# A change to a kernel

A Trainium2 kernel in Tile. Each change is traced through the code before it is run; then its result is given, and at the end why.

## The reference

~~~python
import jax, jax.numpy as jnp
from jax import lax
import numpy as np
D_MODEL = 2048
BATCH = 1
SEQ = 256
DEPTH = 2
N_A_LAYERS = DEPTH // 2
N_B_LAYERS = DEPTH - N_A_LAYERS
CONV_WIDTH = 31
N_HEADS = 16
HEAD_DIM = D_MODEL // N_HEADS
D_FF = -(-(8 * D_MODEL) // (3 * 256)) * 256
BRANCHES = ((128, 1), (512, 4), (2048, 16))
BLOCK = 128
RMS_EPS = 1e-6
LN_EPS = 1e-5
kernel_name = "yoco_conformer_dilated_alibi"
def _rmsnorm(x, g):
    xf = x.astype(jnp.float32)
    y = xf * lax.rsqrt(jnp.mean(xf * xf, axis=-1, keepdims=True) + RMS_EPS)
    return (y * g.astype(jnp.float32)).astype(x.dtype)
def _layernorm(x, g, b):
    xf = x.astype(jnp.float32)
    mu = jnp.mean(xf, axis=-1, keepdims=True)
    var = jnp.mean(jnp.square(xf - mu), axis=-1, keepdims=True)
    y = (xf - mu) * lax.rsqrt(var + LN_EPS) * g.astype(jnp.float32) + b.astype(jnp.float32)
    return y.astype(x.dtype)
def _swiglu(h, w_gate, w_up, w_down):
    return (jax.nn.silu(h @ w_gate) * (h @ w_up)) @ w_down
def _conformer_conv(h, w1, b1, dw, dw_b, ln_g, ln_b, w2, b2):
    u = h @ w1 + b1
    a, gate = jnp.split(u, 2, axis=-1)
    u = a * jax.nn.sigmoid(gate)
    u = lax.conv_general_dilated(
        u, dw[:, None, :].astype(u.dtype), window_strides=(1,),
        padding=[(CONV_WIDTH - 1, 0)],
        dimension_numbers=("NWC", "WIO", "NWC"),
        feature_group_count=u.shape[-1]) + dw_b
    u = jax.nn.silu(_layernorm(u, ln_g, ln_b))
    return u @ w2 + b2
def _alibi_slopes():
    h = jnp.arange(1, N_HEADS + 1, dtype=jnp.float32)
    return jnp.exp2(-8.0 * h / N_HEADS)
def _residue_major(t, d):
    b, s, h, e = t.shape
    L = s // d
    return t.reshape(b, L, d, h, e).transpose(0, 2, 1, 3, 4), L
def _shared_branch_kv(k, v):
    out = []
    for window, d in BRANCHES:
        n_off = window // d
        kr, L = _residue_major(k, d)
        vr, _ = _residue_major(v, d)
        nb = -(-L // BLOCK)
        pad = ((0, 0), (0, 0), (n_off, nb * BLOCK - L), (0, 0), (0, 0))
        idx = jnp.arange(nb)[:, None] * BLOCK + jnp.arange(BLOCK + n_off)[None, :]
        out.append((jnp.pad(kr, pad)[:, :, idx], jnp.pad(vr, pad)[:, :, idx]))
    return out
def _dilated_attention(q, branch_kv):
    b, s, h, e = q.shape
    slopes = _alibi_slopes()
    scale = HEAD_DIM ** -0.5
    outs, lses = [], []
    for (window, d), (k_win, v_win) in zip(BRANCHES, branch_kv):
        n_off = window // d
        qr, L = _residue_major(q, d)
        nb = -(-L // BLOCK)
        qr = jnp.pad(qr, ((0, 0), (0, 0), (0, nb * BLOCK - L), (0, 0), (0, 0)))
        qr = qr.reshape(b, d, nb, BLOCK, h, e)
        scores = jnp.einsum("brnqhe,brnkhe->brnhqk", qr, k_win,
                            preferred_element_type=jnp.float32) * scale
        qi = jnp.arange(BLOCK)[:, None]
        kk = jnp.arange(BLOCK + n_off)[None, :]
        j = qi - kk + n_off
        key_idx = jnp.arange(nb)[:, None, None] * BLOCK + kk[None] - n_off
        valid = (j >= 0) & (j <= n_off) & (key_idx >= 0)
        bias = -slopes[:, None, None] * (d * j).astype(jnp.float32)
        logits = jnp.where(valid[None, None, :, None], scores + bias[None, None, None], -jnp.inf)
        m = jnp.max(logits, axis=-1, keepdims=True)
        p = jnp.exp(logits - m)
        den = jnp.sum(p, axis=-1, keepdims=True)
        o = jnp.einsum("brnhqk,brnkhe->brnqhe", p / den, v_win.astype(jnp.float32))
        lse = (m + jnp.log(den))[..., 0].transpose(0, 1, 2, 4, 3)
        o = o.reshape(b, d, nb * BLOCK, h, e)[:, :, :L].transpose(0, 2, 1, 3, 4).reshape(b, s, h, e)
        lse = lse.reshape(b, d, nb * BLOCK, h)[:, :, :L].transpose(0, 2, 1, 3).reshape(b, s, h)
        outs.append(o)
        lses.append(lse)
    w = jax.nn.softmax(jnp.stack(lses, axis=0), axis=0)
    return jnp.sum(w[..., None] * jnp.stack(outs, axis=0), axis=0)
def setup_inputs(seed: int = 0) -> dict:
    key = jax.random.key(seed)
    ks = jax.random.split(key, 24)
    D, F, W = D_MODEL, D_FF, CONV_WIDTH
    def dense(k, shape, fan_in):
        return jax.random.normal(k, shape, jnp.float32) * (fan_in ** -0.5)
    def gain(k, shape):
        return 1.0 + 0.02 * jax.random.normal(k, shape, jnp.float32)
    def bias(k, shape):
        return 0.02 * jax.random.normal(k, shape, jnp.float32)
    return {
        "x": jax.random.normal(ks[0], (BATCH, SEQ, D), jnp.float32),
        "a_norm_g": gain(ks[1], (N_A_LAYERS, D)),
        "conv_w1": dense(ks[2], (N_A_LAYERS, D, 2 * D), D),
        "conv_b1": bias(ks[3], (N_A_LAYERS, 2 * D)),
        "conv_dw": dense(ks[4], (N_A_LAYERS, W, D), W),
        "conv_dw_b": bias(ks[5], (N_A_LAYERS, D)),
        "conv_ln_g": gain(ks[6], (N_A_LAYERS, D)),
        "conv_ln_b": bias(ks[7], (N_A_LAYERS, D)),
        "conv_w2": dense(ks[8], (N_A_LAYERS, D, D), D),
        "conv_b2": bias(ks[9], (N_A_LAYERS, D)),
        "kv_norm_g": gain(ks[10], (D,)),
        "w_k": dense(ks[11], (D, D), D),
        "w_v": dense(ks[12], (D, D), D),
        "b_norm_g": gain(ks[13], (N_B_LAYERS, D)),
        "w_q": dense(ks[14], (N_B_LAYERS, D, D), D),
        "w_o": dense(ks[15], (N_B_LAYERS, D, D), D),
        "ffn_norm_g": gain(ks[16], (DEPTH, D)),
        "ffn_w_gate": dense(ks[17], (DEPTH, D, F), D),
        "ffn_w_up": dense(ks[18], (DEPTH, D, F), D),
        "ffn_w_down": dense(ks[19], (DEPTH, F, D), F),
        "final_norm_g": gain(ks[20], (D,)),
    }
def reference(x, a_norm_g, conv_w1, conv_b1, conv_dw, conv_dw_b, conv_ln_g, conv_ln_b,
              conv_w2, conv_b2, kv_norm_g, w_k, w_v, b_norm_g, w_q, w_o,
              ffn_norm_g, ffn_w_gate, ffn_w_up, ffn_w_down, final_norm_g):
    b, s, _ = x.shape
    h = x
    shared_kv = None
    for layer in range(DEPTH):
        if layer < N_A_LAYERS:
            a = layer
            h = h + _conformer_conv(_rmsnorm(h, a_norm_g[a]), conv_w1[a], conv_b1[a],
                                    conv_dw[a], conv_dw_b[a], conv_ln_g[a], conv_ln_b[a],
                                    conv_w2[a], conv_b2[a])
        else:
            if layer == N_A_LAYERS:
                kv_in = _rmsnorm(h, kv_norm_g)
                k = (kv_in @ w_k).reshape(b, s, N_HEADS, HEAD_DIM)
                v = (kv_in @ w_v).reshape(b, s, N_HEADS, HEAD_DIM)
                shared_kv = _shared_branch_kv(k, v)
            i = layer - N_A_LAYERS
            q = (_rmsnorm(h, b_norm_g[i]) @ w_q[i]).reshape(b, s, N_HEADS, HEAD_DIM)
            att = _dilated_attention(q, shared_kv).astype(h.dtype).reshape(b, s, D_MODEL)
            h = h + att @ w_o[i]
        h = h + _swiglu(_rmsnorm(h, ffn_norm_g[layer]), ffn_w_gate[layer],
                        ffn_w_up[layer], ffn_w_down[layer])
    return _rmsnorm(h, final_norm_g)
_drawn_inputs = setup_inputs
def setup_inputs(seed=0):
    import zlib
    import numpy as np
    out = dict(_drawn_inputs(seed))
    spreads = {}
    factors = {'a_norm_g': 3.868,
     'conv_b1': 3.753,
     'conv_ln_g': 3.528,
     'conv_ln_b': 4.124,
     'kv_norm_g': 7.289,
     'b_norm_g': 8.0,
     'ffn_norm_g': 3.105,
     'final_norm_g': 2.864}
    for name, (base, spread) in spreads.items():
        noise = np.random.default_rng([zlib.crc32(name.encode()), seed]).standard_normal(out[name].shape)
        drawn = base * np.exp(spread * noise) if base else spread * noise
        out[name] = __import__('jax').numpy.asarray(drawn.astype(out[name].dtype))
    for name, factor in factors.items():
        out[name] = (out[name] * factor).astype(out[name].dtype)
    return out
~~~

## The kernel

This version passes the check below. Parts that the changes do not touch are left out, as marked.

~~~python
from contextlib import ExitStack, contextmanager, nullcontext
import numpy as np
import concourse.bass as bass
import concourse.tile as tile
from concourse import mybir
from concourse._compat import with_exitstack
F32 = mybir.dt.float32
F32R = mybir.dt.float32r
AF = mybir.ActivationFunctionType
ALU = mybir.AluOpType
AX = mybir.AxisListType
PSUM = bass.MemoryType.PSUM
P = 128
D = 2048
S = 256
DT = D // P
F = 5632
FT = F // P
# ... lines 19 to 21 left out
RMS_EPS = 1e-6
LN_EPS = 1e-5
SCALE = P ** -0.5
SLOPES = [2.0 ** (-8.0 * (h + 1) / NH) for h in range(NH)]
BRANCHES = ((128, 1), (512, 4), (2048, 16))
GK, NB = 4, 256
GKV, NBV = 2, 512
RAW, AHEAD = 3, 2
NATIVE = 4
TAPS_OF = [(6, 0)] * 14 + [(6, 6), (3, 16)]
SUMS = 7
SUMS_X = 2 * SUMS
# ... lines 34 to 42 stand in the diff
SUMS_O, REST_O = 3, (0, 1)
ITEMS_2 = "nnnnnnnn", "nnSnSnSn"
SUMS_2, REST_2 = 3, (0, 1)
_VEC = {}
_NV = 0
for _n, _w in (("a_g", DT), ("b1", 2 * DT), ("dw", DT * TAPS), ("dw_b", DT), ("ln_g", DT), ("ln_b", DT),
               ("kv_g", DT), ("b_g", DT), ("f0_g", DT), ("f1_g", DT), ("eps", 2)):
    _VEC[_n] = _NV
    _NV += _w
C_ONES, C_ID, C_DIST, C_CNT = 0, P, 2 * P, 5 * P
_NC = 8 * P
def _constants():
    c = np.zeros((P, _NC), np.float32)
    c[:, C_ONES:C_ONES + P] = 1.0 / D
# ... lines 57 to 59 left out
    for i, (qo, ko) in enumerate(((0, 0), (P, 0), (P, P))):
# ... lines 61 to 73 left out
def trunk(ctx: ExitStack, tc: tile.TileContext, xT, xN, b2, vec, const, w1, w2, wk, wv, wq, wo, wg0, wu0, wd0, wg1, wu1, wd1, fing, out):
# ... lines 75 to 86 left out
    rp = ctx.enter_context(tc.tile_pool(name="rp", bufs=1))
    wp = ctx.enter_context(tc.tile_pool(name="wp", bufs=1))
    sp = ctx.enter_context(tc.tile_pool(name="sp", bufs=2))
# ... lines 90 to 100 left out
    class Joined:
        def __init__(self):
            self.parts = []
        def add(self, tile, n):
            first = sum(k for _, k in self.parts)
            self.parts.append((tile, n))
            return first
        def __getitem__(self, key):
            k = key[1]
            at = k.start if isinstance(k, slice) else k
            for tile, n in self.parts:
# ... lines 112 to 114 left out
            return tile[(key[0], slice(at, at + k.stop - k.start) if isinstance(k, slice) else at, *key[2:])]
    def new_x(pool, name, n=DT):
        return pool.tile([P, n, 2, S], F32R, name=name)
    def joined_x():
        x = Joined()
        x.add(new_x(rp, "x", SUMS_X), SUMS_X)
        x.add(new_x(rp, "xrest", DT - SUMS_X), DT - SUMS_X)
        return x
    blocks = []
    all_sums = []
    aside = set()
# ... lines 126 to 136 stand in the diff
        ahead = [next(plain) for _ in range(2)]
        aside.update(len(blocks) + k for k in outer)
        blocks.extend((*w, k, GKV) for w in ab for k in ahead)
        for item in items[2:len(items) - n_rest]:
# ... lines 141 to 147 stand in the diff
        rest = list(plain)
        assert len(rest) == n_rest and next(sums, None) is None
        blocks.extend((*w, k, GKV) for w in ab for k in rest)
    TURNS = ((0, 0), (1, 0), (0, 1), (1, 1), (0, 2), (0, 3), (1, 2), (1, 3))
    blocks.extend((w1, u, g, GK) for u, g in TURNS)
    for u in range(2, DT):
        plan(w1, u, DT)
    for pair, items in enumerate(ITEMS_2):
# ... lines 156 to 162 stand in the diff
            for pair, items in enumerate(ITEMS_V):
                plan_two((wv, 2 * pair), (wv, 2 * pair + 1), items, items.count("S"), 0)
            for w in (wk, wq):
                for u in range(DT // 2):
                    plan(w, u, DT)
            for pair, items in enumerate(ITEMS_O):
                plan_two((wo, 2 * pair), (wo, 2 * pair + 1), items, items.count("S"), REST_O[pair])
    ready = []
    used = [0]
    conv_pool = []
    places = []
    last_split = {}
    first_w2 = [3]
    on_pool = []
    @contextmanager
    def in_order(eng):
        with tc.issue_after(last_split[eng]) if eng in last_split else nullcontext():
# ... lines 180 to 193 stand in the diff
        def low(hi, lo, raw):
            with in_order("POOL") as made:
                made.append(nc.gpsimd.tensor_tensor(out=lo, in0=raw, in1=hi.bitcast(F32), op=ALU.subtract))
            tc.add_manual_dep(made[-1].ins, (anchor.pop() if anchor else last_split["DVE"]).name,
                              mybir.DependencyInfo(mybir.DependencyClass.Sync, mybir.DependencyReason.DATA), reason="beside")
        while waiting:
            low(*waiting.pop())
    def split(hi, lo, raw, here=True):
        with in_order("ACT") as made:
            made.append(nc.scalar.copy(hi, raw))
        if not here:
            waiting.append((hi, lo, raw))
            if anchor:
                beside()
            return
        with in_order("DVE") as made:
# ... lines 210 to 216 stand in the diff
        if q == 0:
            split(hi, lo, four[:, 0:4:3, :])
            less(t13, four[:, 1:3, :], four[:, 0:2, :])
        elif q == 1:
# ... lines 221 to 232 stand in the diff
        if blocks[i][0] == "sums":
            emit_sums(*blocks[i][1:])
            return
        w, u, g, gk = blocks[i]
        natural = any(w is a for a in (wg0, wu0, wd0, wg1, wu1, wd1))
        shape = [P, gk, GK * NB // gk]
        native = NATIVE if g == 0 and w is w1 else 0
        if w is w2:
            natural = first_w2[0] <= 0
            first_w2[0] -= 1
        if native:
# ... lines 244 to 250 left out
        src = w[u, g].rearrange("p (k n) -> p k n", k=gk)
        with_x = w is w1 and u == 0
        step = gk if not with_x else 1 if g == 0 else 2
        for s in range(0, gk, step):
# ... lines 255 to 257 left out
            nc.sync.dma_start(raw[:, part, :], src[:, part, :])
# ... lines 259 to 262 left out
            if part.start < part.stop:
                nc.scalar.copy(hi[:, part, :], raw[:, part, :])
                eng = nc.gpsimd if w is w1 and u > 1 or w is w2 else nc.vector
                made = eng.tensor_tensor(out=lo[:, part, :], in0=raw[:, part, :], in1=hi[:, part, :].bitcast(F32), op=ALU.subtract)
                if eng is nc.gpsimd:
                    on_pool.append(made.ins)
        ready.append((raw, hi, lo))
        if with_x and g == DT // GK - 1:
            x_loaded()
    def next_block(w, u, g, ahead=AHEAD):
        i = used[0]
        used[0] += 1
        assert blocks[i][0] is w and blocks[i][1:3] == (u, g)
        while len(ready) < min(len(blocks), i + 1 + ahead):
# ... lines 277 to 279 left out
    def later(n, fn):
        queue.append([n, fn])
# ... lines 282 to 293 left out
    def group(bk, x, parts, kt, kt_n):
        tiles = [(kt + i * GK + j, hi[:, j, m * P:(m + 1) * P], lo[:, j, m * P:(m + 1) * P], m) for i, (hi, lo) in enumerate(parts)
                 for j in range(GK) for m in range(2)]
        turned = narrow_first[0] and kt > 0
        def wide():
            for k, hi, _, m in tiles:
                nc.tensor.matmul(bk[:, m, :, :], hi, x[:, k, :, :], start=k == 0, stop=k == kt_n - 1 and turned, skip_group_check=True)
        def narrow():
            for k, _, lo, m in tiles:
                nc.tensor.matmul(bk[:, m, 0, :], lo, x[:, k, 0, :], start=False, stop=k == kt_n - 1 and not turned, skip_group_check=True)
        for fn in (narrow, wide) if turned else (wide, narrow):
            fn()
        narrow_first[0] = not turned
# ... lines 307 to 310 left out
    def project(w, u, kt_n, x):
        bk = bank2()
        n = kt_n // GK
        for g in range(0, n, 2):
            parts = [next_block(w, u, q)[1:] for q in range(g, min(g + 2, n))]
            group(bk, x, parts, g * GK, kt_n)
            for _ in parts:
                tick()
        return bk
    def project_mixed(w, units, x, xf):
        bks = [aux([P, 2, S]) if i else psum[-1].tile([P, 2, S], F32, name="pp", bufs=2) for i in range(len(units))]
        for u, g in TURNS if len(units) > 1 else [(0, g) for g in range(DT // GK)]:
            raw, hi, lo = next_block(w, units[u], g)
            for j in range(GK):
                kt = g * GK + j
                for m in range(2):
# ... lines 327 to 330 left out
                    for i, (a, b) in enumerate(passes):
# ... lines 332 to 336 left out
    def nat(jobs, stop=False):
        for o, xs, hi, _, start in jobs:
            nc.tensor.matmul(o, xs[0], hi, start=start, stop=False, skip_group_check=True)
        for o, xs, hi, _, start in jobs:
            nc.tensor.matmul(o, xs[1], hi, start=False, stop=False, skip_group_check=True)
        last = {id(o): n for n, (o, *_) in enumerate(jobs)}
        for n, (o, xs, _, lo, _) in enumerate(jobs):
# ... lines 344 to 346 left out
    def collect(bk, pool, name, bufs):
        t = pool.tile([P, 2, S], F32, name=name, bufs=bufs)
        nc.scalar.copy(t, bk[:, :, 1, :])
        nc.vector.tensor_tensor(out=t, in0=bk[:, :, 0, :], in1=t, op=ALU.add)
        return t
    def split_scaled(x, i, g, h=None):
        h = hT[:, i, :] if h is None else h
# ... lines 354 to 359 left out
    class Norm:
# ... lines 361 to 363 left out
        def add(self, pair, square=nc.scalar, add=nc.gpsimd):
            sq = sp.tile([P, 2, S], F32, name="sq") if self.n else self.acc
            if square is nc.scalar:
                nc.scalar.activation(sq, pair, AF.Square)
            else:
                square.tensor_tensor(out=sq, in0=pair, in1=pair, op=ALU.mult)
            if self.n:
                add.tensor_tensor(out=self.acc, in0=self.acc, in1=sq, op=ALU.add)
            self.n += 1
# ... lines 373 to 380 left out
        def rstd_nat(self, bank=None):
            st = aux([P, 2]) if bank is None else bank()[:, 0, 0, 0:2]
# ... lines 383 to 389 left out
    def first_banks():
        b = [aux([P, NBV]) for _ in range(3)]
        return [b[0], b[2]], [b[1], one.tile([P, NBV], F32, name="b", tag="one")]
# ... lines 393 to 397 left out
    def sum_up(sums, u, two, h, d, order=None):
        order = order or (lambda eng: nullcontext([]))
        h, d = h.rearrange("p (a b) -> p a b", b=S), wide(d)
        two = two.bitcast(F32)
        hi, lo = (sums[u][:, :, i, :] for i in range(2))
        def op(out, a, b, op):
            with order("DVE") as made:
                made.append(nc.vector.tensor_tensor(out=out, in0=a, in1=b, op=op))
        op(h, two[:, :, 0, :], two[:, :, 1, :], ALU.add)
        a11, a21, a12, a22 = (h[:, j, t * P:(t + 1) * P] for j in range(2) for t in range(2))
        op(d[:, 0, :], a21, a22, ALU.add)
        op(d[:, 1, :], d[:, 0, :], a11, ALU.subtract)
        op(d[:, 2, :], a11, a21, ALU.subtract)
        op(d[:, 3, :], a12, d[:, 1, :], ALU.subtract)
        with order("ACT") as made:
            made.append(nc.scalar.copy(hi, d))
        op(lo, d, hi.bitcast(F32), ALU.subtract)
    n_used = [0]
    def two_blocks(a, b, items, n_sums, n_rest, act, sums, cs, sum_banks, combine):
        u_sums, u_plain = pairs_of(items, n_sums)
        ab = a, b
        begun = [False, False]
        ps = None
        def plain(i, k, stop, ts=(0, 1), parts=None):
            hi, lo = parts or next_block(*ab[i], k)[1:]
            nat([(cs[t][i], tokens(act, k * GKV + j, t), hi[:, j, :], lo[:, j, :], not begun[i] and j == 0)
                 for j in range(GKV) for t in ts], stop)
            begun[i] = True
        def seven(k, start):
            n = n_used[0]
            n_used[0] += 1
            assert all_sums[n][0][0] is a[0] and all_sums[n][2] == k
            two = [[sums[k][:, i, j, :] for j in range(2)] for i in range(4)]
            k0, k1 = 2 * k, 2 * k + 1
            uses = (((ps[0], tokens(act, k0, 0), 0), (cs[0][0], tokens(act, k1, 0), 1)),
                    ((cs[0][1], two[3], 1),),
                    ((ps[1], two[0], 0), (ps[3], two[2], 1)),
                    ((ps[2], two[1], 0), (cs[1][0], tokens(act, k1, 1), 1)))
            for q, use in enumerate(uses):
                hi, lo = next_block("sums", n, q)[1:]
                nat([(o, xs, hi[:, j, :], lo[:, j, :], start and any(o is p for p in ps)) for o, xs, j in use])
                tick()
        ahead = [next(u_plain) for _ in range(2)]
        for i in range(2):
            for k in ahead:
                plain(i, k, False)
                tick()
        body = items[2:len(items) - n_rest]
        for n, item in enumerate(body):
            if item == "S":
                if ps is None:
                    ps = [p for t in sum_banks() for p in t]
                    seven(next(u_sums), True)
                else:
                    seven(next(u_sums), False)
# ... lines 453 to 461 stand in the diff
        return [tile[:, k] for k in range(n)]
    def combine_into(q, ps, order=None):
        p1, p5, p6, p7 = ps
        order = order or (lambda eng: nullcontext([]))
        with order("ACT") as made:
            made.append(nc.scalar.copy(q[0][0], p1))
        for o, p, i in ((q[0][1], p6, q[0][0]), (q[1][0], p7, q[0][1]), (q[1][1], p5, q[1][0]), (q[0][1], p5, q[0][1])):
            with order("DVE") as made:
                made.append(nc.vector.tensor_tensor(out=o, in0=p, in1=i, op=ALU.add))
    def residual_of(c, t):
        return hT[:, 4 * c:4 * c + 4, t * P:(t + 1) * P]
# ... lines 473 to 476 left out
    def plus(o, p):
        nc.vector.tensor_tensor(out=o, in0=p, in1=o, op=ALU.add)
    def combine(half, ps):
        r = [[residual_of(2 * half + i, t) for i in range(2)] for t in range(2)]
        p1, p5, p6, p7 = (wide(p) for p in ps)
        u2, u3 = (wide(room("sq")) for _ in range(2))
# ... lines 483 to 485 left out
        nc.vector.tensor_tensor(out=u3, in0=p7, in1=u2, op=ALU.add)
# ... lines 487 to 490 left out
    def room(name):
        return sp.tile([P, 2, S], F32, name=name).rearrange("p a b -> p (a b)")
# ... lines 493 to 503 left out
    def copied(c, banks):
        for j, b in enumerate(banks):
            nc.scalar.copy(hT[:, 4 * c + 2 * j:4 * c + 2 * j + 2, :], b.rearrange("p (a b) -> p a b", b=S))
    def turned_over(c, banks):
        for j, b in enumerate(banks):
            turn_tiles(c, j, b)
        copied(c, banks)
    def x_of(nx, c, banks, g):
        for j, b in enumerate([turn_tiles(c, j, b) for j, b in enumerate(banks)]):
            for a in range(2):
                split_scaled(nx, 4 * c + 2 * j + a, g(4 * c + 2 * j + a), b[:, a, :])
    class Tokens:
        def __init__(self):
            self.ss = [little("ss", 8) for _ in range(2)]
        def add(self, c, t):
            junk = wide(room("sq"))
            nc.scalar.activation(junk, residual_of(c, t), AF.Square, accum_out=self.ss[t][:, c:c + 1])
        def rstd_nat(self, _=None):
            r = little("rstdn", 2)
            for t in range(2):
                nc.vector.tensor_reduce(out=r[:, t:t + 1], in_=self.ss[t][:, 0:D // NBV], axis=AX.X, op=ALU.add)
            nc.scalar.activation(r, r, AF.Sqrt, scale=1.0 / D, bias=rms_eps)
            nc.vector.reciprocal(r, r)
            self.rn = r
        def rstd(self):
            st = aux([P, S])
            for t in range(2):
                a = sp.tile([P, 2, S], F32, name="sq")[:, 0, 0:P]
                nc.vector.tensor_scalar(out=a, in0=ones, scalar1=self.rn[:, t:t + 1], scalar2=float(D), op0=ALU.mult, op1=ALU.mult)
# ... lines 533 to 535 left out
    def out_tokens(w, items, rests, act, sums, g, first):
        nx = joined_x()
        norm = Tokens()
        for pair in range(2):
            cs_set, ps_set = sets(first + pair)
            cs = cs_set()
            rest, plain = two_blocks((w, 2 * pair), (w, 2 * pair + 1), items[pair], items[pair].count("S"), rests[pair], act, sums, cs,
                                     ps_set, lambda ps: combine(pair, ps))
            for i in range(2):
                for u in rest:
                    plain(i, u, u == rest[-1])
                    tick()
                c = 2 * pair + i
                for t in range(2):
                    plus(residual_of(c, t), wide(cs[t][i]))
                    norm.add(c, t)
                later(2 + 2 * i, lambda c=c, banks=[cs[t][i] for t in range(2)]: x_of(nx, c, banks, lambda j: v(g, j)))
        return nx, norm
# ... lines 554 to 565 stand in the diff
            if n % 2:
                later(4 + n, lambda c=n // 2: nc.gpsimd.dma_start(*reversed(piece(scratch, c))))
        q, here = [], []
        def keep():
            work = rp.tile([P, 8, NBV], F32, name="work", tag="hT")
            q.extend([work[:, 4 + 2 * t + i, :] for i in range(2)] for t in range(2))
            here.append(work[:, 0:4, :])
        later(5 + n, keep)
        def hidden(c, cs, summed):
            if 0 < c < F // NBV - 1:
                emit_block()
                beside()
            if summed:
                for i in range(2):
                    for t in range(2):
                        with in_order("DVE") as made:
                            made.append(nc.vector.tensor_tensor(out=q[t][i], in0=cs[t][i], in1=q[t][i], op=ALU.add))
            for t in range(2):
                g, r = q[t][0], norm.rn[:, t:t + 1]
                with in_order("ACT") as made:
                    made.append(nc.scalar.activation(cs[t][0] if summed else g, g if summed else cs[t][0], AF.Silu, scale=r))
                silu.append(made[-1].ins)
            def product():
                for t in range(2):
                    (g, u), r = q[t], norm.rn[:, t:t + 1]
                    with in_order("DVE") as made:
                        made.append(nc.vector.scalar_tensor_tensor(out=u, in0=u if summed else cs[t][1], scalar=r, in1=cs[t][0] if summed else g, op0=ALU.mult, op1=ALU.mult))
            product()
        def combined(c, ps):
            if c < F // NBV - 1:
# ... lines 596 to 603 stand in the diff
                    for t in range(2):
                        nc.tensor.transpose(b[:, a, t * P:(t + 1) * P], wide(q[t][1])[:, 2 * i + a, :], ident)
                o = hid[:, 4 * c + 2 * i:4 * c + 2 * i + 2, :, :]
                nc.scalar.copy(o[:, :, 0, :], b)
                nc.vector.tensor_tensor(out=o[:, :, 1, :], in0=b, in1=o[:, :, 0, :].bitcast(F32), op=ALU.subtract)
        for c in range(F // NBV):
# ... lines 610 to 621 stand in the diff
            nonlocal hT
            hT = rp.tile([P, DT, S], F32, name="hT", tag="hT")
        later(n, room_again)
        for c in range(D // NBV):
            later(n + 3 * c, lambda c=c: (eng or nc.gpsimd).dma_start(*piece(scratch, c)))
    x = joined_x()
    norm = Norm()
    with tc.tile_pool(name="cv", bufs=1) as cv, tc.tile_pool(name="cvu", bufs=1) as cvu:
        conv_psum = ExitStack()
        psum.append(conv_psum.enter_context(tc.tile_pool(name="psc", bufs=1, space=PSUM)))
        conv_pool.append(cv)
        cT = cv.tile([P, DT, S], F32, name="cT")
        xf = cv.tile([P, NATIVE, S], F32, name="xf")
        diag = cv.tile([P, sum(n for _, n in TAPS_OF), P], F32, name="diag", tag="z")
# ... lines 636 to 646 left out
        def x_loaded():
            nc.sync.dma_start(cst, const)
            nc.sync.dma_start(vecs[:, 3 * DT:], vec[:, 3 * DT:])
            for j in range(0, DT, 2):
                norm.add(hT[:, j:j + 2, :], *((nc.gpsimd, nc.gpsimd) if j < 4 else (nc.scalar, nc.vector)))
        shift = None
        def glu(bk, j):
# ... lines 654 to 656 left out
            nc.vector.scalar_tensor_tensor(out=up[:, j, PAD:], in0=bk[:, 1, :], scalar=v("b1", j), in1=gate, op0=ALU.add, op1=ALU.mult)
# ... lines 658 to 663 left out
        def conv(j):
            n_pool, n_pe = TAPS_OF[j]
            n_vec = TAPS - n_pool - n_pe
            acc = [aux([P, S]) for _ in range(3 if j == DT - 1 else 2)]
            pe_acc = acc[-1]
            begun = n_pe > 0 and j < DT - 1
            parts = []
# ... lines 671 to 676 left out
            def on_vector(k, i):
# ... lines 678 to 680 left out
                else:
                    nc.vector.scalar_tensor_tensor(out=acc[i % 2], in0=win, scalar=w, in1=acc[i % 2], op0=ALU.mult, op1=ALU.add)
            def products(lo, hi):
                for k in range(lo, hi):
                    if k % 4 == 0:
                        parts.append(cv.tile([P, 4, S], F32, name="prod", bufs=3))
                    dst = parts[-1][:, k % 4, :]
# ... lines 688 to 696 left out
            def step(n):
                if n == 0:
                    nonlocal leaves
                    leaves = n_pool + (shift is not None)
# ... lines 701 to 711 left out
                a = parts[0]
                if n == 2:
                    for q in range(4, leaves, 4):
                        m = min(4, leaves - q)
                        nc.gpsimd.tensor_tensor(out=a[:, 0:m, :], in0=a[:, 0:m, :], in1=parts[q // 4][:, 0:m, :], op=ALU.add)
                    for m in (2, 1):
                        nc.gpsimd.tensor_tensor(out=a[:, 0:m, :], in0=a[:, 0:m, :], in1=a[:, m:2 * m, :], op=ALU.add)
                if n == 3:
                    for i, b in enumerate(acc):
                        nc.vector.tensor_tensor(out=cT[:, j, :], in0=b, in1=cT[:, j, :] if i else a[:, 0, :], op=ALU.add)
# ... lines 722 to 732 left out
        def stats(j):
            if j in (0, DT - 2, DT - 1):
                sq = cv.tile([P, S], F32, name=f"sq{j}", bufs=1)
                nc.scalar.activation(sq, cT[:, j, :], AF.Square)
                if j == 0:
                    sqa.append(sq)
            else:
                sq = cv.tile([P, S], F32, name="sq", bufs=2)
                nc.scalar.activation(sq, cT[:, j, :], AF.Square)
                if j < DT - 3:
                    nc.gpsimd.tensor_tensor(out=sqa[0], in0=sqa[0], in1=sq, op=ALU.add)
# ... lines 744 to 746 left out
            if j >= DT - 3:
                nc.tensor.matmul(st[:, 1, :], ones, sq, start=False, stop=j == DT - 1, skip_group_check=True)
        for j in range(DT):
# ... lines 750 to 753 left out
            if j == 11:
                for t in range(2):
                    with tc.issue_after(on_pool[-1]):
                        nc.gpsimd.dma_start(hT[:, :, t * P:(t + 1) * P], b2.rearrange("p (k n) -> p k n", n=P), accum_op=ALU.add)
            if j != 1:
                product = project_mixed(w1, (j, j + 1) if j == 0 else (j,), x, xf)
            bk = next(product)
            if j == 0:
                norm.rstd()
                later(6, set_shift)
                later(8, lambda: nc.gpsimd.tensor_tensor(out=cT[:, 0:2, :], in0=cT[:, 0:2, :], in1=_bc(shift, 2), op=ALU.subtract))
# ... lines 765 to 767 left out
            for n in range(4):
                later(n, lambda step=step, n=n: step(n))
# ... lines 770 to 773 left out
            if j < DT - 3:
                later(12, lambda j=j: stats(j))
            else:
                left.append(j)
# ... lines 778 to 783 left out
        psum.append(ctx.enter_context(tc.tile_pool(name="ps", bufs=1, space=PSUM)))
# ... lines 785 to 789 left out
        four, *pieces = (spare[:, a * NBV:b * NBV].rearrange("p (k n) -> p k n", n=NBV) for a, b in ((0, 4), (4, 6), (6, 8)))
        sums = [cv.tile([P, 4, 2, P], F32R, name="zsums", tag="prod", bufs=3) for _ in range(SUMS_2)]
# ... lines 792 to 827 left out
        for j in range(4, DT, 2):
            later(max(0, j - 6), lambda j=j: prepared(j))
        for k in range(SUMS_2):
            later((11, 14, 17)[k], lambda k=k: sum_up(sums, k, z[:, 2 * k:2 * k + 2, :, :], room("sq"), room("sq")))
        later(12, lambda: load_first_sums(w2, four, *pieces))
        x, norm = out_tokens(w2, ITEMS_2, REST_2, z, sums, "f0_g", 0)
    kept = ctx.enter_context(tc.tile_pool(name="kept", bufs=2, space=bass.MemoryType.DRAM))
    with tc.tile_pool(name="ff", bufs=1) as ff:
        scratch = kept.tile([P, DT * S], F32, name="residual")
        hid = ffn_hidden(ff, scratch, wg0, wu0, x, norm, True, 0)
        buf = ff.tile([P, 6, NBV], F32, name="t", tag="t8")
        sums = places_of(rp.tile([P, SUMS, 4, 2, P], F32R, name="sums", tag="x"), SUMS)
        rest = rp.tile([P, 2, NBV], F32, name="rest", tag="xrest")
        residual_back(8, scratch)
        kept_h = kept.tile([P, DT * S], F32, name="residual")
        later(6, lambda: load_first_sums(wd0, buf[:, 0:4, :], buf[:, 4:6, :], rest))
        for u in range(SUMS):
            later(2 + 3 * u, lambda u=u: sum_up(sums, u, hid[:, 2 * u:2 * u + 2, :, :], room("sq"), room("sq")))
        norm = Tokens()
        def turn_back(c, cs, n):
            for t in range(2):
                plus(residual_of(c, t), wide(cs[t][c % 2]))
                norm.add(c, t)
            nc.gpsimd.dma_start(*reversed(piece(kept_h, c)))
            banks = [cs[t][c % 2] for t in range(2)]
            if c < 2:
                later(n, lambda: turned_over(c, banks))
                return
            later(n, lambda: x_of(x, c, banks, lambda j: v("kv_g", j)))
            later(n + 2, lambda: copied(c, banks))
        for half, items in enumerate(ITEMS_0):
            cs = (first_banks if half else second_banks)()
            rest, plain = two_blocks((wd0, 2 * half), (wd0, 2 * half + 1), items, items.count("S"), 3, hid, sums, cs,
                                     second_banks if half else first_banks, lambda ps: combine(half, ps))
            if half:
                x = joined_x()
                for i in range(8):
                    later(i // 4, lambda i=i: split_scaled(x, i, v("kv_g", i)))
            for i in range(2):
                for u in rest:
                    plain(i, u, u == rest[-1])
                    tick()
                turn_back(2 * half + i, cs, 1 if half else 2 * i + 2)
    with tc.tile_pool(name="at", bufs=1) as ap:
        vn = ap.tile([P, 2, D], F32, name="vn")
        def head(h, q):
# ... lines 874 to 877 left out
            def weights():
# ... lines 879 to 881 left out
                nc.vector.scalar_tensor_tensor(out=e, in0=distm, scalar=-SLOPES[h] / SCALE, in1=sc, op0=ALU.mult, op1=ALU.add)
# ... lines 883 to 905 left out
            for n, fn in zip((1, 3, 4) if h < NH - 2 else (0, 1, 2), (weights, transpose, values)):
                later(n, fn)
        rooms = ap.tile([P, 12, NBV], F32, name="rooms", tag="o")
        sums = places_of(ap.tile([P, SUMS_V, 4, 2, P], F32R, name="xsums", tag="kT"), SUMS_V)
        q = [[rooms[:, 8 + 2 * t + i, :] for i in range(2)] for t in range(2)]
        later(1, lambda: load_first_sums(wv, rooms[:, 0:4, :], rooms[:, 4:6, :], rooms[:, 6:8, :]))
        for k in range(SUMS_V):
            later(2 + 3 * k, lambda k=k: sum_up(sums, k, x[:, 2 * k:2 * k + 2, :, :], room("sq"), room("sq")))
        later(3, norm.rstd_nat)
        for pair, items in enumerate(ITEMS_V):
            cs = (first_banks if pair else second_banks)()
            two_blocks((wv, 2 * pair), (wv, 2 * pair + 1), items, items.count("S"), 0, x, sums, cs, second_banks if pair else first_banks,
                       lambda ps: combine_into(q, ps))
            for t in range(2):
                for i in range(2):
                    c = 2 * pair + i
                    nc.vector.tensor_tensor(out=q[t][i], in0=cs[t][i], in1=q[t][i], op=ALU.add)
                    nc.scalar.activation(vn[:, t, c * NBV:(c + 1) * NBV], q[t][i], AF.Identity, scale=norm.rn[:, t:t + 1])
        later(1, norm.rstd)
        kT = ap.tile([P, DT, S], F32, name="kT")
        o = new_x(ap, "o")
        for u in range(DT // 2):
            if u == DT // 2 - 1:
                for j in range(DT):
                    later(j // GK, lambda j=j: split_scaled(x, j, v("b_g", j)))
            t = collect(project(wk, u, DT, x), ap, "t", 3)
            nc.gpsimd.tensor_tensor(out=kT[:, 2 * u:2 * u + 2, :], in0=t, in1=_bc(norm.r, 2), op=ALU.mult)
        osums = places_of(ap.tile([P, SUMS_O, 4, 2, P], F32R, name="osums"), SUMS_O)
        pieces = [ap.tile([P, 2, NBV], F32, name=f"piece{i}") for i in range(2)]
        residual_back(8, kept_h, nc.sync)
        for u in range(DT // 2):
# ... lines 937 to 940 left out
            if 3 <= u < 3 + SUMS_O:
                later(4, lambda k=u - 3: sum_up(osums, k, o[:, 2 * k:2 * k + 2, :, :], room("sq"), room("sq")))
        later(4, lambda: load_first_sums(wo, ap.tile([P, 4, NBV], F32, name="four", tag="kT"), *pieces))
        x, norm = out_tokens(wo, ITEMS_O, REST_O, o, osums, "f1_g", 1)
    with tc.tile_pool(name="ff", bufs=1) as ff:
        scratch = kept.tile([P, DT * S], F32, name="residual")
        hid = ffn_hidden(ff, scratch, wg1, wu1, x, norm, True, 1)
        ss = [little("ss", 8) for t in range(2)]
        buf = ff.tile([P, 6, NBV], F32, name="t", tag="t8")
        gain = [cst[:, i * NBV:(i + 1) * NBV] for i in range(2)]
        sums = places_of(rp.tile([P, SUMS, 4, 2, P], F32R, name="sums", tag="x"), SUMS)
        rest = rp.tile([P, 2, NBV], F32, name="rest", tag="xrest")
        residual_back(8, scratch)
        later(6, lambda: table(AF.Sqrt, silu[-1]))
        later(6, lambda: load_first_sums(wd1, buf[:, 0:4, :], buf[:, 4:6, :], rest))
        for u in range(SUMS):
            later(2 + 3 * u, lambda u=u: sum_up(sums, u, hid[:, 2 * u:2 * u + 2, :, :], room("sq"), room("sq")))
        def load_gain(half):
            for i in range(2):
                c = 2 * half + i
                nc.gpsimd.dma_start(gain[i], fing[:, c * NBV:(c + 1) * NBV])
        later(3 * SUMS + 2, lambda: load_gain(0))
        def add(c, t, p):
            h = residual_of(c, t)
            plus(h, wide(p))
            junk = sp.tile([P, 2, S], F32, name="sq").rearrange("p a b -> p (a b)")
            nc.vector.scalar_tensor_tensor(out=wide(junk), in0=h, scalar=1.0, in1=h, op0=ALU.mult, op1=ALU.mult,
                                           accum_out=ss[t][:, c:c + 1])
            if c < D // NBV - 1:
                nc.gpsimd.tensor_tensor(out=h, in0=h, in1=wide(gain[c % 2]), op=ALU.mult)
        def done(t, p):
            c = D // NBV - 1
            add(c, t, p)
            r = ss[t][:, 5:6]
            nc.scalar.activation(r, ss[t][:, c:c + 1], AF.Sqrt, scale=1.0 / D, bias=ss[t][:, 4:5])
            nc.vector.reciprocal(r, r)
            o = [wp.tile([P, GKV, NBV], F32, name="raw", bufs=RAW) for _ in range(2)]
# ... lines 978 to 986 left out
        for half, items in enumerate(ITEMS_1):
            cs_set, ps_set = sets(half)
            cs = cs_set()
            if half:
                load_gain(half)
            rest, plain = two_blocks((wd1, 2 * half), (wd1, 2 * half + 1), items, items.count("S"), 3, hid, sums, cs,
# ... lines 993 to 1019 left out
def _layout(x, a_norm_g, conv_w1, conv_b1, conv_dw, conv_dw_b, conv_ln_g, conv_ln_b, conv_w2, conv_b2, kv_norm_g,
            w_k, w_v, b_norm_g, w_q, w_o, ffn_norm_g, ffn_w_gate, ffn_w_up, ffn_w_down, final_norm_g):
    dw = conv_dw[0].reshape(TAPS, DT, P).transpose(2, 1, 0).reshape(P, DT * TAPS)
    parts = [_rows(a_norm_g[0]), _rows(conv_b1[0]), dw, _rows(conv_dw_b[0]), _rows(conv_ln_g[0]), _rows(conv_ln_b[0]),
# ... lines 1024 to 1050 left out
~~~

## The check

Each version is built for the chip and then run in the instruction-level simulator with its race detector on. The run must end, and the outputs must be finite and agree with the reference within bounds. A version can fail by a data race, a semaphore race, a deadlock, NaN or inf, wrong values, a read of memory that it has not written, or a refusal by the build. The simulator fills memory that was never written with NaN and refuses most reads of bytes that still belong to an earlier tile. Tile gives a tile its slot at its first write; tiles of one tag take their slots in the order in which the code first writes them, while other ready work may be reordered; a deadlock over slots is found when the kernel is built.

## Change 1, to the kernel above

~~~diff
--- before.py
+++ after.py
@@ -34,9 +34,10 @@
 HALF_0 = "n" * 8 + "SnnSnSnSnnS" + "nnn"
 ITEMS_0 = HALF_0, "nnnn" + "SnSnSnSnnSnSnSn" + "nnn"
 ITEMS_1 = HALF_0, "nnn" + "SnnSnSn" * 2 + "Sn" + "nnn"
-SUMS_FF = 3
+SUMS_FF = 4
 LATE = 4
-ITEMS_FF = "nnSnSnSn"
+ITEMS_FF = "nnS0S1S0S1"
+LAST_FF = "nnS0S1S0S1"
 ITEMS_V = "nnnnSnSn", "nnSnSnSn"
 SUMS_V = 3
 ITEMS_O = "nnnnSnSn", "nnSnSnSn"
@@ -126,11 +127,11 @@
     def plan(w, u, kt_n, gk=GK):
         blocks.extend((w, u, g, gk) for g in range(kt_n // gk))
     def ff_items(c):
-        return ITEMS_FF if c else ITEMS_FF.replace("S", "n")
+        return "n" * (D // NBV * 2) if not c else LAST_FF if c == F // NBV - 1 else ITEMS_FF
     def pairs_of(items, n_sums):
         n = n_sums if "S" in items else 0
-        return iter(range(n)), iter(range(n, len(items)))
-    def plan_two(a, b, items, n_sums, n_rest, outer=()):
+        return iter(range(n)), iter(range(items.count("S"), len(items.replace("1", ""))))
+    def plan_two(a, b, items, n_sums, n_rest, outer=(), slots=(0,)):
         sums, plain = pairs_of(items, n_sums)
         ab = a, b
         assert items.startswith("nn") and "S" not in items[len(items) - n_rest:]
@@ -141,7 +142,11 @@
             if item == "S":
                 k = next(sums)
                 blocks.extend(("sums", len(all_sums), q, GKV) for q in range(4))
-                all_sums.append((a, b, k))
+                all_sums.append((a, b, k, slots[len(all_sums) % len(slots)]))
+            elif item in "01":
+                if item == "0":
+                    k = half = next(plain)
+                blocks.append((*ab[int(item)], half, GKV))
             else:
                 k = next(plain)
                 blocks.extend((*w, k, GKV) for w in ab)
@@ -156,7 +161,7 @@
         plan_two((w2, 2 * pair), (w2, 2 * pair + 1), items, items.count("S"), REST_2[pair])
     for wg, wu, wd in ((wg0, wu0, wd0), (wg1, wu1, wd1)):
         for c in range(F // NBV):
-            plan_two((wg, c), (wu, c), ff_items(c), ff_items(1).count("S"), 0, (0, 2) if c > 1 else ())
+            plan_two((wg, c), (wu, c), ff_items(c), ff_items(c).count("S"), 0, (1, 2) if c > 1 else (), (0, 1) if c < F // NBV - 1 else (0,))
         for half, items in enumerate(ITEMS_1 if wd is wd1 else ITEMS_0):
             plan_two((wd, 2 * half), (wd, 2 * half + 1), items, items.count("S"), 3)
         if wd is wd0:
@@ -180,14 +185,18 @@
             made = []
             yield made
         last_split[eng] = made[-1].ins
-    def load_sums(n):
-        a, b, k = all_sums[n]
+    def load_sums(n, w, slot):
+        m = next((m for m in range(n, len(all_sums)) if all_sums[m][3] == slot), None)
+        if m is None or all_sums[m][0][0] is not w:
+            return
+        a, b, k, _ = all_sums[m]
         src = [w[c, k].rearrange("p (k n) -> p k n", k=GKV) for w, c in (a, b)]
-        nc.gpsimd.dma_start(places[0][:, 0:4:3, :], src[0])
-        nc.gpsimd.dma_start(places[0][:, 1:3, :], src[1])
-    def load_first_sums(w, *here):
-        places[:] = here
-        load_sums(next(n for n, s in enumerate(all_sums) if s[0][0] is w))
+        four = places[2 + slot]
+        nc.gpsimd.dma_start(four[:, 0:4:3, :], src[0])
+        nc.gpsimd.dma_start(four[:, 1:3, :], src[1])
+    def load_first_sums(w, four, t13, t24, *more):
+        places[:] = t13, t24, four, *more
+        load_sums(next(n for n, s in enumerate(all_sums) if s[0][0] is w), w, 0)
     waiting = []
     anchor = []
     def beside():
@@ -210,7 +219,9 @@
             made.append(nc.vector.tensor_tensor(out=lo, in0=raw, in1=hi.bitcast(F32), op=ALU.subtract))
     def emit_sums(n, q, _):
         hi, lo = (wp.tile([P, GKV, NBV], F32R, name=n, bufs=AHEAD + 2) for n in ("whi", "wlo"))
-        four, t13, t24 = places
+        (w, _), _, _, slot = all_sums[n]
+        t13, t24 = places[0:2]
+        four = places[2 + slot]
         def less(o, a, b):
             with in_order("DVE") as made:
                 made.append(nc.vector.tensor_tensor(out=o, in0=a, in1=b, op=ALU.subtract))
@@ -221,12 +232,11 @@
             split(hi[:, 1, :], lo[:, 1, :], four[:, 2, :])
             less(t24[:, 0, :], four[:, 2, :], t13[:, 0, :])
             less(t24[:, 1, :], four[:, 3, :], t24[:, 0, :])
+            load_sums(n + 1, w, slot)
         elif q == 2:
             split(hi, lo, t13)
         else:
             split(hi, lo, t24)
-            if n + 1 < len(all_sums) and all_sums[n + 1][0][0] is all_sums[n][0][0]:
-                load_sums(n + 1)
         ready.append((None, hi, lo))
     def emit_block():
         i = len(ready)
@@ -453,9 +463,10 @@
                 if "S" not in body[n + 1:]:
                     combine(ps)
             else:
-                k = next(u_plain)
-                for i in range(2):
-                    plain(i, k, n == len(body) - 1 and not n_rest)
+                if item != "1":
+                    k = next(u_plain)
+                for i in range(2) if item == "n" else [int(item)]:
+                    plain(i, k, not n_rest and not any(t in f"n{i}" for t in body[n + 1:]))
                     tick()
         return list(u_plain), plain
     def places_of(tile, n):
@@ -554,12 +565,14 @@
     def ffn_hidden(ff, scratch, wg, wu, x, norm, by_tokens, first):
         nonlocal hT
         hid = Joined()
-        hid.add(new_x(ff, "hid", FT - LATE), FT - LATE)
+        hid.add(new_x(ff, "hid", FT - 2 * LATE), FT - 2 * LATE)
+        early = ff.tile([P, 4, NBV], F32, name="early", tag="early")
         rooms = ff.tile([P, 2, 2, NBV], F32, name="rooms", tag="late")
-        sums = places_of(ff.tile([P, SUMS_FF, 4, 2, P], F32R, name="xsums", tag="t8"), SUMS_FF)
+        sums = places_of(ff.tile([P, SUMS_FF - 1, 4, 2, P], F32R, name="xsums", tag="t8"), SUMS_FF - 1)
+        sums.append(x.parts[0][0][:, 0:2 * SUMS_FF:2, :, P:S])
         later(2, lambda: norm.rstd_nat(bank2))
         for k in range(SUMS_FF):
-            later(3 + 3 * k, lambda k=k: sum_up(sums, k, x[:, 2 * k:2 * k + 2, :, :], room("sq"), room("sq")))
+            later(3 + 3 * k + k // 3, lambda k=k: sum_up(sums, k, x[:, 2 * k:2 * k + 2, :, :], room("sq"), room("sq")))
         for n in range(2 * D // NBV):
             if not by_tokens:
                 later(3 + n, lambda c=n // 2, t=n % 2: turn_over(c, t, bank2()[:, 0, :, :].rearrange("p a b -> p (a b)")))
@@ -596,8 +609,8 @@
                 anchor[:] = [last_split["DVE"]]
             combine_into(q, ps, in_order)
         def turned(c, cs):
-            if c == F // NBV - 1:
-                hid.add(ff.tile([P, LATE, 2, S], F32R, name="hid2", tag="late"), LATE)
+            if c >= F // NBV - 2:
+                hid.add(ff.tile([P, LATE, 2, S], F32R, name="hidlate", tag="early" if c < F // NBV - 1 else "late"), LATE)
             for i in range(2):
                 b = cs[1][i].rearrange("p (a b) -> p a b", b=S)
                 for a in range(2):
@@ -610,12 +623,13 @@
             items = ff_items(c)
             cs_set, ps_set = sets(first + c)
             cs = cs_set()
-            two_blocks((wg, c), (wu, c), items, SUMS_FF, 0, x, sums, cs, ps_set,
+            two_blocks((wg, c), (wu, c), items, items.count("S"), 0, x, sums, cs, ps_set,
                        lambda ps: combined(c, ps))
             if c == 0:
-                load_first_sums(wg, here[0], rooms[:, 0, :, :], rooms[:, 1, :, :])
+                load_first_sums(wg, here[0], rooms[:, 0, :, :], rooms[:, 1, :, :], early)
+                load_sums(next(n for n, s in enumerate(all_sums) if s[0][0] is wg), wg, 1)
             hidden(c, cs, "S" in items)
-            later(5, lambda c=c, cs=cs: turned(c, cs))
+            later(2, lambda c=c, cs=cs: turned(c, cs))
         return hid
     def residual_back(n, scratch, eng=None):
         def room_again():
~~~

### Trace

1. Diff, hunk by hunk.
 - Constants: SUMS_FF becomes 4; ITEMS_FF and LAST_FF become "nnS0S1S0S1".
 - `ff_items`, `pairs_of`, `plan_two`: c = 0 gets eight n; new items "0" and "1" each emit one block; `all_sums` gains a slot.
 - The ff plan: `outer` becomes (1, 2); slots are (0, 1), but (0,) for c = 10.
 - `load_sums`, `load_first_sums`: places become t13, t24, four, and an optional second four.
 - `emit_sums`: the four is picked by slot; the reload moves from q 3 to q 1.
 - `two_blocks`: half items, and a new stop rule.
 - `ffn_hidden`: hid shrinks to 36, tile `early` is new, the fourth sums lie inside x, and `sum_up` 3 runs at 13.
 - `turned`: tags early/late, delay 5 becomes 2. The caller's count changes and slot 1 gets a first load.

2. Do the plan and the consumer agree? `items.replace("1", "")` is "nnS0SS0S", length 8, so plain is range(4, 8) and sums is range(4). Ahead takes 4 and 5, the two "0" take 6 and 7, and "1" reuses `half`. In `two_blocks`, "1" keeps `k`, which the S branch never assigns. Rest is empty, as the assert wants. For c = 0, "n" * 8 gives range(0, 8). Other phases pass `items.count("S")`, so their start is unchanged. The sequences match.

3. Slots. w2 gives n = 0..2. For ff0, c = 1..9 hold n = 3..38, odd in slot 1 and even in slot 0; c = 10 holds 39..42, all slot 0. First load: from n = 3, slot 0 finds 4; the second call finds 3 for slot 1. n = 3 at q 1 loads 5, n = 4 loads 6. Last trips: n = 37 finds its next slot 1 at n = 65, which is wg1, and returns; n = 38 loads 39; n = 42 finds 43, which is wd0, and returns. wd0 holds 43..54, wv 55..59, wo 60..64, so ff1 begins at 65, again in slot 1; its last slot-1 search finds None and returns. Phases with one four only see slot 0, so `places[3]` is not indexed there.

4. Does the earlier reload overwrite a needed four? q 0 reads four[0], [3] and makes t13; q 1 reads four[2], [3] and t13. The load is issued after those reads; q 2 and q 3 read only t13 and t24. Tile orders the DMA behind those readers as a write after read, also in c = 10, where one four is reused each time.

5. The first sums of c = 1 are block 4 there. At the end of c = 0 only its blocks 0 and 1 are emitted (AHEAD 2), and both loads stand before `hidden`. So n = 3 meets a written `early` and new places.

6. `aside` with (1, 2): at the last q 3 (block L-2) emission reaches L, the next c's block 0. `combine` then sets the anchor; "1" at L-1 emits block 1, which is aside, so `if anchor: beside()` fires. `hidden` emits block 2 and calls `beside()`. Each `lo` is made before its matmul, and each manual dependency points back to an earlier DVE instruction. Outstanding whi tiles are L-1 to L+2, four, equal to the AHEAD + 2 slots.

7. The fourth sums: `x.parts[0][0][:, 0:8:2, :, P:S]` has shape [P, 4, 2, 128], the same as the other sums, in F32R. It covers x[0], x[2], x[4], x[6], tokens 128..255. Who still reads those? In c = 0, plain pairs 0..3 read them: ticks 1 to 4 for pairs 0, 1; 5 and 6 for pair 2; 7 and 8 for pair 3. `sum_up` 0, 1, 2 at 3, 6, 9 read them too. `sum_up` 3 runs at 3 + 9 + 1 = 13, inside the 16 ticks of c = 0, behind all of these in program order.

8. Inside `sum_up` 3, `two` is x[6..7]; `op(h, ...)` reads it first, and the hi copy and lo subtract write later from `d`. So the self-overlap on x[6] is ordered. From c = 1 on, `seven` names tokens(k0, 0), tokens(k1, 0), tokens(k1, 1), never tokens(k0, 1); k1 is odd and plain pairs are 4..7. The overwritten halves are dead. Operands start at partition 0 and have legal engines.

9. `early` is 4·512·4 = 8192 bytes; hidlate is 4·2·256·4 = 8192; hid loses 8192. xsums stays 3·4·2·128·4 = 12288. The space is unchanged.

10. Tag reuse. `turned(9)` runs at tick 2 of c = 10 and first writes hidlate in tag early; the last use of `early` is n = 37, in c = 9. `turned(10)` takes tag late after n = 42 has used t13 and t24 in c = 10. Parts are joined as 36, then 36..39, then 40..43, matching 4c, and no two-tile slice straddles parts. wd0 reaches pairs 20 and 21 only in rest.

11. Delay 2 for `turned`: the transposes reuse cs[1][i] after `product()` was issued in `hidden`. The next c takes those banks as ps only at its first S, after 4 ticks, so tick 2 is safer than 5. q is rewritten only by the later combine.

12. The stop rule: for i = 0 the second "0" sees "S1" remaining and stops, yet the last `seven` still adds to cs[0][0], cs[0][1], cs[1][0]. Does closing a group early lose sums? These matmuls have start False, and in `nat` every matmul has skip_group_check=True. The Trainium skill's PSUM page says last_mm acts as 0x0 and the bits stay set until another first_mm, so they accumulate. The ps groups get no stop from `seven`, yet `combine` reads them, so an unstopped read is not new. i = 1 gets stop at the final "1".

13. `combine` reads ps while "1" writes cs[t][1]: different banks. `hidden` reads cs after both. The bodies of `tick` and `later` are left out; the argument uses only that a delay counts ticks.

14. Weighing: no place fails on every schedule or on some. The riskiest new access is the sums written into x, closed by `3 + 3 * k + k // 3` giving 13 and by the uses in `seven`, which skip tokens(k0, 1). The remaining doubt is accumulation after a stop. The forecast is that it passes.

Verdict before the run: it passes the check (chance of passing: 84 in 100).

### Result

The version passed the check.

## Why change 1 passed

A near version gave wrong values:

~~~text
output 0 (1, 256, 2048): relative error 4.589e-01 (under 2e-2 is asked for); farthest at (0, 219, 736): 0.8649575114250183 for -8.30636978149414
~~~

From that version to this one:

~~~diff
--- before.py
+++ after.py
@@ -38,5 +38,5 @@
 LATE = 4
 ITEMS_FF = "nnS0S1S0S1"
-LAST_FF = "nnSnSnSn"
+LAST_FF = "nnS0S1S0S1"
 ITEMS_V = "nnnnSnSn", "nnSnSnSn"
 SUMS_V = 3
~~~

The place most likely to break is the fourth sums, which have no storage of their own: `sums.append(x.parts[0][0][:, 0:2 * SUMS_FF:2, :, P:S])` puts them over x[0], x[2], x[4] and x[6], tokens 128..255. The code's rule is that after `sum_up` 3 (tick 13 of c = 0) nothing may read those halves as activations. `LAST_FF = "nnS0S1S0S1"` keeps it at c = 10: four S give plain `range(4, 8)`, and `seven` reads `tokens(k0, 0)`, `tokens(k1, 0)` and `tokens(k1, 1)`, never `tokens(k0, 1)`.

The near version had `LAST_FF = "nnSnSnSn"`. There `items.count("S")` is 3, so plain is range(3, 8), and pair 3 runs `tokens(act, k * GKV + j, t)` for both t. With j = 0, t = 1 it reads x[6], tokens 128..255, which hold `sums[3][:, 3]`. The read is ordered and the bytes are finite, so neither the race detector nor a NaN need fire. Chunk 10 of both `ffn_hidden` calls is then wrong for tokens 128..255. The message gives finite wrong values, 4.589e-01 against 2e-2, farthest at token 219, inside that half.

The trace in hindsight. Steps 7 and 8 decided it, with step 3's walk to c = 10: "plain pairs are 4..7" from c = 1 on, the last chunk included, and `seven` skips `tokens(k0, 1)`. The near version broke the first of these at c = 10, where pair 3 became a plain pair.

Step 11 is false in "q is rewritten only by the later combine": `hidden` also writes q, in `out=q[t][i]` and `out=u` (the Silu writes q only at c = 0; with sums it writes `cs[t][0]`). These follow that combine, so tick 2 still precedes them.

Step 12's "every matmul has skip_group_check=True" rests partly on left-out lines, the tail of `nat`. The pass settles its doubt about sums added after a stop for the simulator; a chip was not run. Step 13 counts `later` among the bodies left out, but its `queue.append([n, fn])` is printed.

To carry over. When a change stores new data over part of a live tile, list every later reader of that tile through the last loop trip, and check that each special schedule string for a first or last trip leaves the overwritten slices unread.
